# A change to a kernel

A Trainium2 kernel in raw Bass. Each change is traced through the code before it is run; then its result is given, and at the end why.

## The inputs

From the reference program:

~~~python
D_MODEL = 1024
BATCH = 1
SEQ = 512
DEPTH = 2
DEC_BATCH = 8
DEC_SEQ = 4
PAST_LEN = 2048
PAGE_SIZE = 128
HEAD_DIM = 64
N_Q_HEADS = 12
N_KV_HEADS = 4
GQA_GROUP = N_Q_HEADS // N_KV_HEADS
WINDOW = 128
Q_BLOCK = WINDOW
ROPE_THETA = 10000.0
CONV_CH = N_Q_HEADS * HEAD_DIM
CONV_W = 3
N_MEM = 256
N_X_HEADS = 4
X_DIM = N_X_HEADS * HEAD_DIM
D_FF = 4 * D_MODEL
N_MIXERS = 2
N_ATT_LAYERS = (DEPTH + 1) // 2
N_CONV_LAYERS = DEPTH // 2
ATT_IN = N_Q_HEADS * HEAD_DIM + 2 * N_KV_HEADS * HEAD_DIM + X_DIM
CONV_IN = 3 * CONV_CH + X_DIM
MIX_OUT = CONV_CH + X_DIM
EPS = 1e-6
NEG = -1e30
kernel_name = "hybrid_swa_sink_shortconv_memxattn_step"
_drawn_inputs = setup_inputs
def setup_inputs(seed: int = 0) -> dict:
    key = jax.random.key(seed)
    ks = jax.random.split(key, 24)
    f32 = jnp.float32
    def nrm(k, shape, scale=1.0):
        return jax.random.normal(k, shape, f32) * scale
    def gain(k, shape):
        return 1.0 + 0.05 * jax.random.normal(k, shape, f32)
    return {
        "x_prompt": nrm(ks[0], (BATCH, SEQ, D_MODEL)),
        "x_sample": nrm(ks[1], (DEC_BATCH, DEC_SEQ, D_MODEL)),
        "mem_prompt": nrm(ks[2], (BATCH, N_MEM, D_MODEL)),
        "cache_swa_k": nrm(ks[3], (N_ATT_LAYERS, DEC_BATCH, WINDOW, N_KV_HEADS, HEAD_DIM)),
        "cache_swa_v": nrm(ks[4], (N_ATT_LAYERS, DEC_BATCH, WINDOW, N_KV_HEADS, HEAD_DIM)),
        "state_conv": nrm(ks[5], (N_CONV_LAYERS, DEC_BATCH, CONV_W - 1, CONV_CH)),
        "cache_mem_k": nrm(ks[6], (DEPTH, DEC_BATCH, N_MEM, N_X_HEADS, HEAD_DIM)),
        "cache_mem_v": nrm(ks[7], (DEPTH, DEC_BATCH, N_MEM, N_X_HEADS, HEAD_DIM)),
        "norm_mix": gain(ks[8], (DEPTH, D_MODEL)),
        "w_in_att": nrm(ks[9], (N_ATT_LAYERS, D_MODEL, ATT_IN), D_MODEL ** -0.5),
        "q_norm_att": gain(ks[10], (N_ATT_LAYERS, HEAD_DIM)),
        "k_norm_att": gain(ks[11], (N_ATT_LAYERS, HEAD_DIM)),
        "sinks": nrm(ks[12], (N_ATT_LAYERS, N_Q_HEADS), 0.5),
        "w_in_conv": nrm(ks[13], (N_CONV_LAYERS, D_MODEL, CONV_IN), D_MODEL ** -0.5),
        "conv_w": nrm(ks[14], (N_CONV_LAYERS, CONV_W, CONV_CH), CONV_W ** -0.5),
        "norm_mem": gain(ks[15], (DEPTH, D_MODEL)),
        "w_mem_kv": nrm(ks[16], (DEPTH, D_MODEL, 2 * X_DIM), D_MODEL ** -0.5),
        "q_norm_x": gain(ks[17], (DEPTH, HEAD_DIM)),
        "k_norm_x": gain(ks[18], (DEPTH, HEAD_DIM)),
        "w_out": nrm(ks[19], (DEPTH, MIX_OUT, D_MODEL), MIX_OUT ** -0.5),
        "norm_mlp": gain(ks[20], (DEPTH, D_MODEL)),
        "w_up": nrm(ks[21], (DEPTH, D_MODEL, D_FF), D_MODEL ** -0.5),
        "w_down": nrm(ks[22], (DEPTH, D_FF, D_MODEL), D_FF ** -0.5),
    }
def setup_inputs(seed=0):
    import zlib
    import numpy as np
    out = dict(_drawn_inputs(seed))
    spreads = {}
    factors = {'q_norm_att': 5.609, 'sinks': 8.0, 'q_norm_x': 8.0}
    for name, (base, spread) in spreads.items():
        noise = np.random.default_rng([zlib.crc32(name.encode()), seed]).standard_normal(out[name].shape)
        drawn = base * np.exp(spread * noise) if base else spread * noise
        out[name] = __import__('jax').numpy.asarray(drawn.astype(out[name].dtype))
    for name, factor in factors.items():
        out[name] = (out[name] * factor).astype(out[name].dtype)
    return out
~~~

## The kernel

This version passes the check below. Parts that the changes do not touch are left out, as marked.

~~~python
from contextlib import ExitStack
import numpy as np
import concourse.bass as bass
from concourse import mybir
D = 1024
SEQ = 512
SB, ST = 8, 4
NS = SB * ST
NT = SEQ + NS
HALF = NT // 2
KC = D // 128
NMEM = 256
HD = 64
NQH, NKV, NXH = 12, 4, 4
GRP = NQH // NKV
CONVC = NQH * HD // 128
FF = 4 * D
GROUPS = FF // D
WROW = 2 * GRP * ST
PAST = 2048
EPS = 1e-6
NEG = -1e30
SCALE = HD ** -0.5
DUO = 256
Q_MEM, Q_ATT, Q_OUT0 = 0, 2, 5
Q_MLP0 = 7
Q_CONV = Q_MLP0 + 4 * GROUPS
Q_OUT1 = Q_CONV + 5
Q_MLP1 = Q_OUT1 + 2
QUADS = Q_MLP1 + 4 * GROUPS
C_G = 0
C_HG = C_G + 48
C_CW = C_HG + 6
C_SINK = C_CW + 18
C_SROW = C_SINK + 12
C_IDENT = C_SROW + 4
C_ONES = C_IDENT + 128
C_HEAD = C_ONES + 128
C_SWAP = C_HEAD + 128
C_MASKP = C_SWAP + 128
C_MASKS = C_MASKP + 256
C_BLK = C_MASKS + 132
C_ST = C_BLK + 2 * SB
C_EPS = C_ST + 96
C_ZERO = C_EPS + 1
C_N = C_ZERO + 1
def build_kernel(nc, xT, memT, wst, cst, rope, swakT, swav, xkT, xv, yT, o_kp, o_vp, o_cp, o_mk, o_mv,
                 o_ks, o_vs, o_vn, o_cs):
    f32, f32r = mybir.dt.float32, mybir.dt.float32r
    ALU, ACT = mybir.AluOpType, mybir.ActivationFunctionType
    base = [(nc.sbuf_base + 63) // 64 * 64]
    def place(name, shape, dt=f32, at=None):
        size = int(np.prod(shape[1:])) * 4
        where = base[0] if at is None else at
        if at is None:
            base[0] += (size + 31) // 32 * 32
            assert base[0] <= nc.sbuf_usable_end, (name, base[0], nc.sbuf_usable_end)
        return nc.alloc_sbuf_tensor_at(name, shape, dt, offset=where), where
    X, _ = place("x_res", [128, KC, NT])
# ... lines 60 to 65 left out
    z0, _ = place("z0", [128, 12, NT], at=at_act[1])
# ... lines 67 to 76 left out
    NORM_TO = [0, 1, 1, 0]
# ... lines 78 to 84 left out
    tmp, at_tmp = place("tmp", [128, 6, NT])
# ... lines 86 to 88 left out
    con, _ = place("con", [128, C_N])
# ... lines 90 to 105 left out
    cs, _ = place("cs", [128, 2, NT], at=at_pt)
    st, _ = place("st", [128, 3, 5, 4])
    with ExitStack() as ctx:
        def sem(name):
            return ctx.enter_context(nc.semaphore(name))
        zps = [ctx.enter_context(nc.psum_tensor(f"zps{i}", [128, 2, 512], f32)) for i in range(2)]
        tps = ctx.enter_context(nc.psum_tensor("tps", [128, 2, 512], f32))
        ops = ctx.enter_context(nc.psum_tensor("ops", [128, 2, 512], f32))
        w_in = [sem(f"w_in{d}") for d in range(2)]
        w_his = [sem(f"w_his{d}") for d in range(2)]
        w_his_half, w_los_half = sem("w_his_half"), sem("w_los_half")
        w_los = [sem(f"w_los{d}") for d in range(2)]
        z_full = [sem(f"z_full{s}") for s in range(2)]
        z_free = [sem(f"z_free{s}") for s in range(2)]
        ld = {n: sem("ld_" + n) for n in ("con", "con2", "mem0", "mem1", "x", "rope", "kt", "vb", "kx0", "kx1", "vx0", "vx1")}
        m_hi, m_full, m_los = sem("m_hi"), sem("m_full"), [sem(f"m_lo{l}") for l in range(2)]
        a_his, a_los = sem("a_his"), sem("a_los")
        sq_acc, pool_ch = sem("sq_acc"), sem("pool_chain")
        s_full, s_sd, s_rstd = sem("s_full"), sem("s_sd"), sem("s_rstd")
        n_sq, n_ms, n_sd, n_out = (sem("n_" + s) for s in ("sq", "ms", "sd", "out"))
        r_sw, r_sin, r_out = sem("r_sw"), sem("r_sin"), sem("r_out")
        zeroed, kz_rdy = sem("zeroed"), sem("kz_rdy")
        v_t, v_out = sem("v_t"), sem("v_out")
        ch = sem("dve_chain")
        u_sq, u_hi, u_lo = sem("u_sq"), sem("u_hi"), sem("u_lo")
        g_s, g_max, g_sink, g_exp, g_p, g_t, g_pt, g_o, g_ohi, g_olo = (
            sem("g_" + s) for s in ("s", "max", "sink", "exp", "p", "t", "pt", "o", "ohi", "olo"))
        qp_rdy, kt_new = sem("qp_rdy"), sem("kt_new")
        c_o, c_tail, c_hi, c_lo = (sem("c_" + s) for s in ("o", "tail", "hi", "lo"))
        b_out, win_out, vn_out, stored = (sem(s) for s in ("b_out", "win_out", "vn_out", "stored"))
        y_out = sem("y_out")
        ident = con[:, C_IDENT:C_IDENT + 128]
        ones = con[:, C_ONES:C_ONES + 128]
        headones = con[:, C_HEAD:C_HEAD + 128]
        swap = con[:, C_SWAP:C_SWAP + 128]
        eps = con[:, C_EPS:C_EPS + 1]
        def gain(norm, k):
            return con[:, C_G + 8 * norm + k:C_G + 8 * norm + k + 1]
        def hgain(i, a=0, b=128):
            return con[a:b, C_HG + i:C_HG + i + 1]
        def tap(j, c):
            return con[:, C_CW + 6 * j + c:C_CW + 6 * j + c + 1]
        def halves(ap2d):
            return ap2d.rearrange("p (h t) -> p h t", h=2)
        def zp(slot, n=HALF):
            return zps[slot][:, :, 0:n]
        def full(eng, q, p):
            eng.wait_ge(z_full[p % 2], q * 2 + (p // 2 + 1))
        def taken(eng, q, p):
            eng.wait_ge(z_free[p % 2], q * 2 + (p // 2 + 1))
        def next_duo(q, p):
            nq, nd = (q, 1) if p == 0 else (q + 1, 0)
            return None if isinstance(nq, int) and nq >= QUADS else (nq, nd)
        NORMS = [("mem", l, c) for l in range(2) for c in range(2)]
        N_ATT = len(NORMS)
        NORMS += [("att", 0, i) for i in range(8)]
        N_QX = [len(NORMS), len(NORMS) + 2]
        NORMS += [("qx", 0, 8), ("qx", 0, 9), ("qx", 1, 0), ("qx", 1, 1)]
        def norm_cols(n):
            return NMEM if NORMS[n][0] == "mem" else NT
        def norm_src(n):
            kind, l, i = NORMS[n]
            return tmp[:, 4, i * 256:(i + 1) * 256] if kind == "mem" else Zs[l][:, i, :]
        def norm_gain(n):
            kind, l, i = NORMS[n]
            return 4 + l if kind == "mem" else (2 + l if kind == "qx" else (1 if i < 2 else 0))
        def norm_panel(n):
            kind, l, i = NORMS[n]
            q0 = {"mem": l, "att": Q_ATT, "qx": Q_ATT if l == 0 else Q_CONV}[kind]
            return q0 + i // 4, i % 4
        GR = [("swa", blk, kv) for blk in range(SEQ // 128) for kv in ((2, 3, 0, 1) if blk == 1 else range(NKV))]
# ... lines 177 to 181 left out
        def units(j):
            return {"swa": GRP, "xp": 4, "ss": 4, "sx": 1}[GR[j][0]]
        def width(j):
            kind, a, b = GR[j]
            return (128 if a == 0 else 256) if kind == "swa" else (132 if kind == "ss" else 256)
        def first_sink(j):
            kind, a, b = GR[j]
            return {"swa": 3 * b, "ss": NQH}.get(kind)
        def score_cols(j, u):
            if j < 2:
                return ops[:, j, u * 128:(u + 1) * 128]
            s = zps[j % 2] if j < G_L1 else tps
            return s[:, u // 2, (u % 2) * 256:(u % 2) * 256 + width(j)]
        J_SS = GR.index(("ss", 0, 0))
        J_SX = [GR.index(("sx", l, 0)) for l in range(2)]
        WITH_SX = range(J_SX[0] + 1, J_SX[0] + 5)
        assert [GR[j][2] for j in WITH_SX] == [0, 1, 2, 3]
        assert [GR[j][2] for j in (J_SS - 1, J_SS + 1, J_SS + 4, J_SS + 5)] == [3, 2, 1, 0]
        PRODUCT, last_use, prod_need = [], [None, None], {}
        def add_product(key, banks, first=True, last=True):
            if first:
                prod_need[key] = max([last_use[k] for k in banks if last_use[k] is not None], default=None)
            if last:
                for k in banks:
                    last_use[k] = len(PRODUCT)
                PRODUCT.append(key)
# ... lines 208 to 215 left out
        def products_at(j):
            keys = [GR[j]] if GR[j][0] in ("swa", "xp") and GR[j][2] % 2 == 1 or j == J_SX[1] else []
            if j in (J_SS, J_SS + 4):
                keys.append(("ss", 0, (j - J_SS) // 4))
            return [PRODUCT.index(key) for key in keys]
        XCOL = 512 - 16 * SB
        P_L0 = len(PRODUCT) - 3
        def out_of_banks(n):
            return (g_olo, n + 1) if n < P_L0 else (g_ohi, n + 1)
        def with_sx(n):
            return PRODUCT[n] in [GR[j] for j in WITH_SX]
        def product_chunks(n):
            kind, a, b = PRODUCT[n]
            own = list(range(b // 2 * 3, b // 2 * 3 + 3)) + ([6 + b // 2] if with_sx(n) else [])
            return {"swa": own, "xp": (6 + b // 2,), "ss": range(b * 3, b * 3 + 3), "sx": (6, 7)}[kind]
# ... lines 231 to 253 left out
        def at_s(j):
            return 4 + 3 * (j - G_L1)
# ... lines 256 to 258 left out
        def _(sp):
            for i in range(2):
                sp.dma_start(memx[:, 4 * i:4 * i + 4, :], memT[:, 4 * i:4 * i + 4, :]).then_inc(ld[f"mem{i}"], 16)
            for d in range(2):
                sp.dma_start(stage[:, d], wst[d]).then_inc(w_in[d], 16)
            with sp.Fori(1, QUADS) as q:
                for d in range(2):
                    sp.wait_ge(w_los[d], q)
                    sp.dma_start(stage[:, d].rearrange("p k n -> p (k n)"),
                                 wst.rearrange("a p k n -> (a p) (k n)")[bass.ds(q * 256 + d * 128, 128), :]
                                 ).then_inc(w_in[d], 16)
        @block.tensor
        def _(pe):
            tfree, ofree = [None], [None]
            def take(cell):
                if cell[0] is not None:
                    pe.wait_ge(*cell[0])
            def panel(q, p, hi, lo, c0=0, c1=NT, ready=None, guard=True, order=range(KC), between=None):
                d, slot, w = p // 2, p % 2, (p % 2) * 128
                if not guard and p == 0:
# ... lines 279 to 285 left out
                for j, k in enumerate(order):
# ... lines 287 to 293 left out
                    if j == KC - 1:
                        mm.then_inc(z_full[slot], 1)
                    if between is not None:
                        between(j)
            def colsum(n, cols):
                pe.wait_ge(sq_acc, n)
                take(tfree)
                parts = 2 if cols > 512 else 1
                w = cols // parts
                for h in range(parts):
                    mm = pe.matmul(tps[:, h, 0:w], ones, pacc[:, h * w:(h + 1) * w], start=True, stop=True)
                mm.then_inc(s_full, 1)
                tfree[0] = (s_sd, n)
            def headsum(n):
                pe.wait_ge(n_sq, n + 1)
                take(tfree)
                parts = 2 if norm_cols(n) > 512 else 1
                w = norm_cols(n) // parts
                for h in range(parts):
                    mm = pe.matmul(tps[:, h, 0:w], headones, tmp[:, n % 2, h * w:(h + 1) * w], start=True, stop=True)
                mm.then_inc(n_ms, 1)
                tfree[0] = (n_sd, n + 1)
            def swapped(r):
                pe.wait_ge(n_out, N_ATT + r + 1)
                take(ofree)
                for h in range(2):
                    mm = pe.matmul(ops[:, h, 0:HALF], swap, z0[:, r, h * HALF:(h + 1) * HALF], start=True, stop=True)
                mm.then_inc(r_sw, 1)
                ofree[0] = (r_out, r + 1)
            def turn_memv(n):
                l, c = n // 2, n % 2
                taken(pe, Q_MEM + l, 2 + c)
                take(ofree)
                for t in range(2):
                    mm = pe.transpose(ops[:, t, 0:128], tmp[:, 5, c * 256 + t * 128:c * 256 + (t + 1) * 128], ident)
                mm.then_inc(v_t, 1)
                ofree[0] = (v_out, n + 1)
            def turn_v(c):
                taken(pe, Q_ATT + 2, 2 + c)
                take(ofree)
                for t in range(4):
                    pe.transpose(ops[:, 0, t * 128:(t + 1) * 128], z0[:, 10 + c, t * 128:(t + 1) * 128], ident)
                pe.transpose(ops[0:NS, 1, 0:128], z0[:, 10 + c, SEQ:NT], ident).then_inc(v_t, 1)
                ofree[0] = (v_out, 5 + c)
            def scores(j):
                kind, a, b = GR[j]
                if j == 0:
                    take(ofree)
                    ofree[0] = (g_max, 2)
                if j in (2, 3):
                    for p in (2, 3):
                        taken(pe, Q_OUT0 - 1, p)
                if 4 <= j < G_L1:
                    pe.wait_ge(g_max, j - 1)
                if j >= G_L1:
                    take(tfree)
                if j < 4:
                    pe.wait_ge(kz_rdy, 2)
                    pe.wait_ge(r_out, 5 if b < 2 else 8)
                for u in range(units(j)):
                    out = score_cols(j, u)
                    if kind == "swa":
                        mm = pe.matmul(out, z0[:, 2 + (b // 2) * 3 + u, a * 128:(a + 1) * 128],
                                       kz[:, b, max(a - 1, 0) * 128:(a + 1) * 128], start=True, stop=True)
                    elif kind == "xp":
                        pe.wait_ge(n_out, N_QX[a] + 2)
                        mm = pe.matmul(out, Zs[a][:, (8 if a == 0 else 0) + b // 2, u * 128:(u + 1) * 128],
                                       memkz[:, a, b, :], start=True, stop=True)
                    elif kind == "ss":
                        pe.wait_ge(kt_new, 2)
                        pe.wait_ge(qp_rdy, 1)
                        for bb in range(4):
                            at = u * 4 * (128 + WROW) + bb * 128
                            mm = pe.matmul(out, qwin.rearrange("p k r -> p (k r)")[:, at:at + 128],
                                           kt[:, u // 2, u % 2 * 4 + bb, :], start=(bb == 0), stop=(bb == 3))
                    else:
                        pe.wait_ge(qp_rdy, 2 + a)
                        for hb in range(2):
                            pe.wait_ge(ld[f"kx{hb}"], 16 * (a + 1))
                            for hp in range(2):
                                for bb in range(4):
                                    c = (hb * 4 + bb) * 128
                                    mm = pe.matmul(out, (qpad0, qpad1)[a][:, hp, c:c + 128], kxs[hb][:, hp, bb, :],
                                                   start=(hb == 0 and hp == 0 and bb == 0),
                                                   stop=(hb == 1 and hp == 1 and bb == 3))
                mm.then_inc(g_s, 1)
            def turn_p(j):
                pe.wait_ge(g_p, j + 1)
                take(tfree)
                for u in range(units(j)):
                    for t in range(width(j) // 128):
                        mm = pe.transpose(tps[:, t, u * 128:(u + 1) * 128], sm[j % 3][:, u, t * 128:(t + 1) * 128], ident)
                    if GR[j][0] == "ss":
                        mm = pe.transpose(tps[0:NS, 1, u * 128:(u + 1) * 128], sm[j % 3][:, u, 160:192], ident)
                mm.then_inc(g_t, 1)
                tfree[0] = (g_pt, j + 1)
            def values(j):
# ... lines 391 to 413 left out
                if b % 2 == 1:
                    mm.then_inc(g_o, 1)
            def values_ss(hp):
                pe.wait_ge(g_pt, J_SS + 1)
                pe.wait_ge(ld["vb"], 16)
                pe.wait_ge(*out_of_banks(prod_need[("ss", 0, hp)]))
                c0 = hp * SB * WROW
                pe.matmul(ops[:, hp, 0:SB * WROW], vn[0:NS, hp * 128:(hp + 1) * 128],
                          pts[0:NS, 1, c0:c0 + SB * WROW], start=True, stop=False, skip_group_check=True)
                for bb in range(SB):
                    mm = pe.matmul(ops[:, hp, bb * WROW:(bb + 1) * WROW], vb[:, bb, hp * 128:(hp + 1) * 128],
                                   pts[:, 0, c0 + bb * WROW:c0 + (bb + 1) * WROW],
                                   start=False, stop=(bb == SB - 1), skip_group_check=True)
                mm.then_inc(g_o, 1)
            def values_sx(l, samples, hps):
                j = J_SX[l]
# ... lines 430 to 442 left out
            def attention_0():
                for j in range(2, G_L1 + 3):
                    if j < G_L1:
                        scores(j)
                    if j == 2:
                        turn_v(1)
                    if j - 2 < G_L1:
                        turn_p(j - 2)
                    if 0 <= j - 3 < G_L1:
                        values(j - 3)
                    if j - 3 in (J_SS, J_SS + 4):
                        values_ss((j - 3 - J_SS) // 4)
            def out_proj(q0, l, ready, order):
                for m in range(8):
                    if m == 0:
                        panel(q0, 0, *act_hl[l], ready=ready, order=order)
                    else:
                        panel(q0 + m // 4, m % 4, *act_hl[l])
            def mlp_group(q, l, u0, first=None, stat=None):
                for m in range(8):
                    panel(q + m // 4, m % 4, *act_hl[1 - l], ready=first if m == 0 else None)
                    if m == 0 and stat:
                        colsum(stat, NT)
                for m in range(8):
                    panel(q + (2 + m // 4), m % 4, *act_hl[l], ready=(lambda k: (u_lo, u0 + (k + 1))) if m == 0 else None)
            def mlp(q0, l, first, stat):
                mlp_group(q0, l, 32 * l, first, stat)
                with pe.Fori(1, GROUPS) as g:
                    mlp_group(g * 4 + q0, l, g * 8 + 32 * l)
            def normed(n):
                return lambda k: (a_los, 8 * n + k + 1)
# ... lines 474 to 480 left out
                        headsum(2 * l + p - 1)
                    if p == 3:
                        turn_memv(2 * l)
                    if (l, p) == (1, 0):
                        turn_memv(1)
            for i in range(12):
                panel(Q_ATT + i // 4, i % 4, *act_hl[0], ready=normed(0) if i == 0 else None)
                if i == 0:
                    turn_memv(3)
                    colsum(2, NT)
                if 1 <= i <= 10:
                    headsum(N_ATT + i - 1)
                if 2 <= i <= 9:
                    swapped(i - 2)
                if i == 10:
                    scores(0)
                    scores(1)
                if i == 11:
                    turn_v(0)
            attention_0()
            out_proj(Q_OUT0, 0, lambda k: (g_olo, O0_READY[k]), range(KC))
            mlp(Q_MLP0, 0, normed(1), 3)
            def between_sx(k):
                mm = values_sx(1, (k,), (0, 1))
                if k == SB - 1:
                    mm.then_inc(g_o, 1)
            for i in range(20):
                panel(Q_CONV + i // 4, i % 4, *act_hl[1], ready=normed(2) if i == 0 else None,
# ... lines 509 to 524 left out
        def _(dve):
            chained = [0]
            def link(ins):
                chained[0] += 1
                ins.then_inc(ch, 1)
                dve.wait_ge(ch, chained[0])
            def split_lo(q, d):
                dve.wait_ge(w_his[d], q + 1)
                dve.tensor_tensor(w_lo[:, d], stage[:, d], w_hi[:, d].bitcast(f32), ALU.subtract).then_inc(w_los[d], 1)
            def split_next(q, p):
                if p % 2 == 0 and next_duo(q, p):
                    split_lo(*next_duo(q, p))
            def take_scaled(q, p, out, cols=NT):
                full(dve, q, p)
                if cols > 512:
                    ins = dve.tensor_tensor(halves(out), zp(p % 2), halves(rstd[:, :]), ALU.mult)
                else:
                    ins = dve.tensor_tensor(out, zps[p % 2][:, 0, 0:cols], rstd[:, 0:cols], ALU.mult)
                ins.then_inc(z_free[p % 2], 1)
            def inv_rms(n, cols):
                dve.wait_ge(s_sd, n)
                dve.reciprocal(rstd[:, 0:cols], tmp[:, 2, 0:cols]).then_inc(s_rstd, 1)
                dve.wait_ge(s_rstd, n)
            def head_norm(n):
                kind, l, i = NORMS[n]
                cols = norm_cols(n)
                dve.wait_ge(n_sd, n + 1)
                taken(dve, *norm_panel(n))
                link(dve.reciprocal(tmp[:, 3, 0:cols], tmp[:, 2, 0:cols]))
                src = norm_src(n)
                if kind == "mem":
                    dve.wait_ge(zeroed, 1)
                    for hf in range(2):
                        r = slice(64 * hf, 64 * hf + 64)
                        ins = dve.scalar_tensor_tensor(out=memkz[r, l, 2 * i + hf, :], in0=src[r],
                                                       scalar=hgain(norm_gain(n), r.start, r.stop),
                                                       in1=tmp[r, 3, 0:cols], op0=ALU.mult, op1=ALU.mult)
                else:
                    ins = dve.scalar_tensor_tensor(out=src, in0=src, scalar=hgain(norm_gain(n)), in1=tmp[:, 3, :],
                                                   op0=ALU.mult, op1=ALU.mult)
                ins.then_inc(n_out, 1)
            def rotary_sin(r):
                dve.wait_ge(r_sw, r + 1)
                if r:
                    dve.wait_ge(r_out, r)
                dve.tensor_tensor(halves(tmp[:, 5, :]), ops[:, :, 0:HALF], halves(cs[:, 1, :]), ALU.mult).then_inc(r_sin, 1)
            def spread_keys(r):
                dve.wait_ge(r_out, r + 1)
                dve.wait_ge(zeroed, 2)
                for hf in range(2):
                    s = slice(64 * hf, 64 * hf + 64)
                    ins = dve.tensor_copy(kz[s, 2 * r + hf, :], z0[s, r, 0:SEQ])
                ins.then_inc(kz_rdy, 1)
            def turned_memv(n):
                l, c = n // 2, n % 2
                dve.wait_ge(v_t, n + 1)
                dve.tensor_copy(memv[:, l, :, c * 128:(c + 1) * 128], ops[:, :, 0:128]).then_inc(v_out, 1)
            def norm_lo(n, k, norm):
                dve.wait_ge(a_his, 8 * n + k + 1)
                hi, lo = act_hl[NORM_TO[n]]
                dve.scalar_tensor_tensor(out=lo[:, k, :], in0=X[:, k, :], scalar=gain(norm, k),
                                         in1=hi[:, k, :].bitcast(f32), op0=ALU.mult, op1=ALU.subtract).then_inc(a_los, 1)
            def residual(q, m):
                p = m % 4
                full(dve, q + m // 4, p)
                dve.wait_ge(z_free[p % 2], (q + m // 4) * 2 + p // 2)
                dve.tensor_tensor(halves(X[:, m, :]), zp(p % 2), halves(X[:, m, :]), ALU.add).then_inc(z_free[p % 2], 1)
            def maxes(j):
                kind, a, b = GR[j]
                n, w = units(j), width(j)
                dve.wait_ge(g_s, j + 1)
                if j >= 3:
                    dve.wait_ge(g_t, j - 2)
                n0 = first_sink(j)
                for u in range(n):
                    if kind == "swa":
                        mask = con[:, C_MASKP + 256 - w:C_MASKP + 256]
                    elif kind == "ss":
                        mask = con[:, C_MASKS:C_MASKS + 132]
                    else:
                        mask = con[:, C_ZERO:C_ZERO + 1].broadcast_to([128, w])
                    first = 3.0e38 if n0 is None else nsink[:, n0 + u:n0 + u + 1]
                    ins = dve.tensor_tensor_reduce(out=sm[j % 3][:, u, 0:w], in0=score_cols(j, u), in1=mask, scale=-SCALE, scalar=first,
                                                   op0=ALU.add, op1=ALU.min, accum_out=st[:, j % 3, 0, u:u + 1])
                ins.then_inc(g_max, 1)
                if n0 is not None:
                    dve.wait_ge(g_max, j + 1)
                    dve.tensor_tensor(st[:, j % 3, 2, 0:n], st[:, j % 3, 0, 0:n], nsink[:, n0:n0 + n],
                                      ALU.subtract).then_inc(g_sink, 1)
# ... lines 614 to 631 left out
            def product_lo(n):
                dve.wait_ge(g_ohi, n + 1)
                hi, lo = act_hl[0]
                for dst, src in product_parts(n):
                    ins = dve.tensor_tensor(dst(lo, 0), src, dst(hi, 0).bitcast(f32), ALU.subtract)
                ins.then_inc(g_olo, 1)
            def attention_0():
                for j in range(2, G_L1 + 4):
                    if j < G_L1:
                        maxes(j)
                    if 0 <= j - 4 < G_L1:
                        for n in products_at(j - 4):
                            product_lo(n)
                    if j - 1 < G_L1:
                        normalise(j - 1)
            def out_proj(q0, n, norm):
                for m in range(8):
                    split_next(q0 + m // 4, m % 4)
                    residual(q0, m)
                    taken(dve, q0 + m // 4, m % 4)
                    norm_lo(n, m, norm)
            def hidden_lo(l, u, m):
                dve.wait_ge(u_hi, u + 1)
                hi, lo = act_hl[l]
                dve.tensor_tensor(lo[:, m, :], tmp[:, 3 + m % 2, :], hi[:, m, :].bitcast(f32),
                                  ALU.subtract).then_inc(u_lo, 1)
            def mlp_group(q, l, u0, first=False, stat=None, then=None):
                for m in range(8):
# ... lines 660 to 665 left out
                    dve.scalar_tensor_tensor(out=halves(tmp[:, m % 2, :]), in0=zp(m % 2), scalar=0.0,
                                             in1=halves(rstd[:, :]), op0=ALU.max, op1=ALU.mult).then_inc(z_free[m % 2], 1)
                    if m >= 1:
                        hidden_lo(l, u0 + (m - 1), m - 1)
# ... lines 670 to 676 left out
            def mlp(q0, l, stat, then):
                mlp_group(q0, l, 32 * l, first=l == 0, stat=stat)
                with dve.Fori(1, GROUPS - 1) as g:
                    mlp_group(g * 4 + q0, l, g * 8 + 32 * l)
                mlp_group(q0 + 4 * (GROUPS - 1), l, 32 * l + 8 * (GROUPS - 1), then=then)
            def memory_lo(k):
                l, cols = 0, slice(0, NMEM)
                dve.wait_ge(m_hi, k + 1)
                dve.scalar_tensor_tensor(out=act_hl[1][1][:, k, cols], in0=memx[:, k, :], scalar=gain(4 + l, k),
                                         in1=act_hl[1][0][:, k, cols].bitcast(f32), op0=ALU.mult,
                                         op1=ALU.subtract).then_inc(m_los[l], 1)
# ... lines 688 to 698 left out
            for l in range(2):
                for p in range(4):
                    q = Q_MEM + l
                    if (l, p) != (0, 0):
                        split_next(q, p)
                    take_scaled(q, p, tmp[:, 4 + p // 2, (p % 2) * 256:(p % 2) * 256 + 256], NMEM)
                    norm_lo(0, 4 * l + p, 0)
                    if p in (1, 2):
                        head_norm(2 * l + p - 1)
                    if p == 3:
                        turned_memv(2 * l)
                    if (l, p) == (1, 0):
                        turned_memv(1)
            dve.wait_ge(ld["rope"], 16)
            dve.wait_ge(ld["con2"], 16)
            for i in range(12):
                q, p = Q_ATT + i // 4, i % 4
                split_next(q, p)
                if i == 0:
                    turned_memv(3)
                    inv_rms(2, NT)
                take_scaled(q, p, z0[:, i, :])
                if 2 <= i <= 9:
                    rotary_sin(i - 2)
                if 1 <= i <= 10:
                    head_norm(N_ATT + i - 1)
                if i in (3, 4):
                    spread_keys(i - 3)
                if i == 10:
                    maxes(0)
                    maxes(1)
                if i == 11:
                    normalise(0)
            attention_0()
            dve.wait_ge(b_out, 16)
            out_proj(Q_OUT0, 1, 2)
            mlp(Q_MLP0, 0, 3, (2, 1))
            for i in range(20):
                q, p = Q_CONV + i // 4, i % 4
                split_next(q, p)
# ... lines 739 to 742 left out
                else:
# ... lines 744 to 767 left out
                    if what == 2:
                        dve.tensor_tensor(oconv[:, c, :], tmp[:, 4, :], tmp[:, 0, :], ALU.mult).then_inc(c_o, 1)
                if i in (1, 2):
                    head_norm(N_QX[1] + i - 1)
# ... lines 772 to 785 left out
        def _(act):
            sd_free = [None]
            def copy(out, in_, **kw):
                return act.activation(out, in_, ACT.Copy, **kw)
            def split_hi(q, d, first=False):
                act.wait_ge(w_in[d], q * 16 + 16)
                if not first:
                    act.wait_ge(z_full[1], q * 2 + (d - 1))
                copy(w_hi[:, d], stage[:, d]).then_inc(w_his[d], 1)
            def split_next(q, p):
                if p % 2 == 0 and next_duo(q, p):
                    split_hi(*next_duo(q, p), first=isinstance(q, int) and next_duo(q, p)[0] == 0)
            def root(src, dst, mean_of, sem_in, n, sem_out, free):
                act.wait_ge(sem_in, n)
                if sd_free[0]:
                    act.wait_ge(*sd_free[0])
                act.activation(dst, src, ACT.Sqrt, bias=eps, scale=1.0 / mean_of).then_inc(sem_out, 1)
                sd_free[0] = free
            def root_tokens(n, cols):
                src, dst = (tps[:, :, 0:HALF], halves(tmp[:, 2, :])) if cols > 512 else (tps[:, 0, 0:cols], tmp[:, 2, 0:cols])
                root(src, dst, D, s_full, n, s_sd, (s_rstd, n))
            def root_heads(n):
                cols = norm_cols(n)
                src, dst = (tps[:, :, 0:HALF], halves(tmp[:, 2, :])) if cols > 512 else (tps[:, 0, 0:cols], tmp[:, 2, 0:cols])
                root(src, dst, HD, n_ms, n + 1, n_sd, (n_out, n + 1))
            def square(n):
                taken(act, *norm_panel(n))
                if n >= 2:
                    act.wait_ge(n_ms, n - 1)
                act.activation(tmp[:, n % 2, 0:norm_cols(n)], norm_src(n), ACT.Square).then_inc(n_sq, 1)
            def norm_hi(n, k, norm):
                copy(act_hl[NORM_TO[n]][0][:, k, :], X[:, k, :], scale=gain(norm, k)).then_inc(a_his, 1)
            def exps(j):
                b, n, w = j % 3, units(j), width(j)
                act.wait_ge(g_max, j + 1)
                for u in range(n):
                    ins = act.activation(sm[b][:, u, 0:w], sm[b][:, u, 0:w], ACT.Exp, bias=st[:, b, 0, u:u + 1],
                                         scale=-1.0, accum_out=st[:, b, 1, u:u + 1])
                if first_sink(j) is not None:
                    act.wait_ge(g_sink, sum(first_sink(i) is not None for i in range(j + 1)))
                    ins = act.activation(st[:, b, 2, 0:n], st[:, b, 2, 0:n], ACT.Exp)
                ins.then_inc(g_exp, 1)
# ... lines 828 to 843 left out
            def product_out(n):
                act.wait_ge(g_o, n + 1)
                if n == P_L0:
                    act.wait_ge(vn_out, 32)
                for dst, src in product_parts(n):
                    ins = copy(dst(act_hl[0][0], 0) if n < P_L0 else dst(ocross, 6), src)
                ins.then_inc(g_ohi, 1)
            def turned_v(c):
                act.wait_ge(v_t, 5 + c)
                copy(vp[:, :, c * 128:(c + 1) * 128], ops[:, 0, :].rearrange("p (t d) -> p t d", t=4))
                copy(vn[0:NS, c * 128:(c + 1) * 128], ops[0:NS, 1, 0:128]).then_inc(v_out, 1)
            def attention_0():
                for j in range(2, G_L1 + 3):
                    if j == 2:
                        turned_v(1)
                    if j - 2 < G_L1:
                        probs_out(j - 2)
                    if j < G_L1:
                        exps(j)
                    if 0 <= j - 3 < G_L1:
                        for n in products_at(j - 3):
                            product_out(n)
            def out_proj(q0, n, norm):
                for m in range(8):
                    split_next(q0 + m // 4, m % 4)
                    taken(act, q0 + m // 4, m % 4)
                    norm_hi(n, m, norm)
            def mlp_group(q, l, u0, first=False, stat=None, then=None, last=False):
                for m in range(8):
# ... lines 873 to 876 left out
                    if m >= 2 or not first:
                        act.wait_ge(u_lo, u0 + (m - 1))
                    act.activation(tmp[:, 3 + m % 2, :], tmp[:, m % 2, :], ACT.Square).then_inc(u_sq, 1)
                    act.wait_ge(u_sq, u0 + (m + 1))
                    copy(act_hl[l][0][:, m, :], tmp[:, 3 + m % 2, :]).then_inc(u_hi, 1)
                for m in range(8):
                    split_next(q + (2 + m // 4), m % 4)
                    if then is not None:
                        taken(act, q + 2 + m // 4, m % 4)
                        norm_hi(then[0], m, then[1])
                    if last:
                        taken(act, q + 2 + m // 4, m % 4)
                        act.dma_start(yT[:, m, :], X[:, m, :]).then_inc(y_out, 16)
            def mlp(q0, l, stat, then, last):
                mlp_group(q0, l, 32 * l, first=l == 0, stat=stat)
                with act.Fori(1, GROUPS - 1) as g:
                    mlp_group(g * 4 + q0, l, g * 8 + 32 * l)
                mlp_group(q0 + 4 * (GROUPS - 1), l, 32 * l + 8 * (GROUPS - 1), then=then, last=last)
            def memory_hi(l, k):
                copy(act_hl[1][0][:, k, l * NMEM:(l + 1) * NMEM], memx[:, k, :], scale=gain(4 + l, k)).then_inc(m_hi, 1)
            act.dma_start(con[:, 0:C_IDENT], cst[:, 0:C_IDENT]).then_inc(ld["con"], 16)
            def memory_full(k):
                act.wait_ge(sq_acc, 1)
                copy(msq[:, k, :], memx[:, k, :], scale=gain(5, k)).then_inc(m_full, 1)
            act.wait_ge(ld["con"], 16)
            act.wait_ge(ld["mem0"], 16)
            for k in range(4):
                memory_hi(0, k)
            act.wait_ge(ld["mem1"], 16)
            act.dma_start(con[:, C_IDENT:C_N], cst[:, C_IDENT:C_N]).then_inc(ld["con2"], 16)
            act.dma_start(X[:, :, :], xT).then_inc(ld["x"], 16)
            act.dma_start(cs[:, :, :], rope).then_inc(ld["rope"], 16)
            for k in range(4, KC):
                memory_hi(0, k)
# ... lines 911 to 914 left out
            memory_hi(1, 1)
            split_hi(0, 1, first=True)
            act.wait_ge(ld["con2"], 16)
            memory_full(0)
# ... lines 919 to 923 left out
            act.wait_ge(ld["x"], 16)
            for l in range(2):
                for p in range(4):
                    if (l, p) != (0, 0):
                        split_next(Q_MEM + l, p)
                    norm_hi(0, 4 * l + p, 0)
                    if p < 2:
                        square(2 * l + p)
                    if p in (1, 2):
                        root_heads(2 * l + p - 1)
            for i in range(12):
                split_next(Q_ATT + i // 4, i % 4)
                if i == 0:
                    root_tokens(2, NT)
                if i < 10:
                    square(N_ATT + i)
                if 1 <= i <= 10:
                    root_heads(N_ATT + i - 1)
                if i == 10:
                    exps(0)
                    exps(1)
                if i == 11:
                    turned_v(0)
            attention_0()
            act.wait_ge(b_out, 16)
# ... lines 949 to 977 left out
        def _(pool):
            n_chain = [0]
            def link(ins):
                n_chain[0] += 1
                ins.then_inc(pool_ch, 1)
                pool.wait_ge(pool_ch, n_chain[0])
# ... lines 984 to 998 left out
            def spread_queries(src, dst):
                for h in range(4):
                    r = slice(64 * (h % 2), 64 * (h % 2) + 64)
                    ins = pool.tensor_copy(dst[r, h // 2, :].rearrange("p (b r) -> p b r", r=144)[:, :, h * 4:h * 4 + 4],
                                           src(h // 2)[r, SEQ:NT].rearrange("p (b t) -> p b t", b=SB))
                ins.then_inc(qp_rdy, 1)
# ... lines 1005 to 1009 left out
            for n in (4, 2):
                link(pool.tensor_tensor(msq[:, 0:n, :], msq[:, 0:n, :], msq[:, n:2 * n, :], ALU.add))
            pool.tensor_tensor(pacc[:, 0:NMEM], msq[:, 0, :], msq[:, 1, :], ALU.add).then_inc(sq_acc, 1)
            for k in range(KC):
                pool.wait_ge(m_full, k + 1)
                pool.tensor_tensor(act_hl[1][1][:, k, NMEM:2 * NMEM], msq[:, k, :],
                                   act_hl[1][0][:, k, NMEM:2 * NMEM].bitcast(f32), ALU.subtract).then_inc(m_los[1], 1)
            pool.wait_ge(ld["x"], 16)
            sum_squares(2, X, NT, lambda k: None)
            pool.dma_start(vb[:, :, :], swav).then_inc(ld["vb"], 16)
            for l in range(2):
                pool.wait_ge(m_los[l], KC)
            pool.wait_ge(m_hi, 16)
            pool.dma_start(kt[:, :, :, 0:128], swakT).then_inc(ld["kt"], 16)
            for p in (2, 3):
                full(pool, Q_ATT - 1, p)
            pool.memset(kz[:, :, :], 0.0).then_inc(zeroed, 1)
            pool.wait_ge(ld["rope"], 16)
            for r in range(8):
                if r:
                    pool.wait_ge(r_out, r)
                pool.wait_ge(n_out, N_ATT + r + 1)
                link(pool.tensor_tensor(tmp[:, 4, :], z0[:, r, :], cs[:, 0, :], ALU.mult))
                pool.wait_ge(r_sin, r + 1)
                pool.tensor_tensor(z0[:, r, :], tmp[:, 4, :], tmp[:, 5, :], ALU.add).then_inc(r_out, 1)
            pool.wait_ge(r_out, 8)
            pool.wait_ge(ld["kt"], 16)
            for hp in range(2):
                pool.tensor_copy(kt[:, hp, :, 128:132], z0[:, hp, SEQ:NT].rearrange("p (b t) -> p b t", b=SB)).then_inc(kt_new, 1)
            pool.wait_ge(n_out, N_QX[0] + 2)
            link(pool.memset(qwin[:, :, :], 0.0))
            for c in range(6):
                for hf in range(2):
                    r, at = slice(64 * hf, 64 * hf + 64), (hf * GRP + c % GRP) * ST
                    ins = pool.tensor_copy(qwin[r, c // GRP * SB:(c // GRP + 1) * SB, at:at + ST],
                                           z0[r, 2 + c, SEQ:NT].rearrange("p (b t) -> p b t", b=SB))
            ins.then_inc(qp_rdy, 1)
            pool.wait_ge(kt_new, 2)
            pool.dma_start(o_ks, kt[:, :, :, ST:132]).then_inc(win_out, 16)
            pool.dma_start(o_kp, z0[:, 0:2, SEQ - 128:SEQ]).then_inc(b_out, 16)
            pool.wait_ge(ld["vb"], 16)
            pool.dma_start(o_vs.rearrange("b s d -> s b d"), vb[ST:128, :, :]).then_inc(win_out, 16)
# ... lines 1052 to 1061 left out
            for l in range(2):
                if l == 1:
                    pool.wait_ge(n_out, N_QX[1] + 2)
                    link(pool.memset(qpad1[:, :, :], 0.0))
                    spread_queries(lambda hp: z1[:, hp, :], qpad1)
# ... lines 1067 to 1087 left out
def kernel(**inputs):
# ... lines 1089 to 1091 left out
    def duos(w):
        return w.reshape(KC, 128, -1, DUO).transpose(2, 1, 0, 3)
    def feat(a):
        return a.reshape(-1, KC, 128).transpose(2, 1, 0)
# ... lines 1096 to 1102 left out
    def mlp(l):
        for g in range(GROUPS):
            parts.append(x["w_up"][l][:, g * D:(g + 1) * D])
            parts.append(x["w_down"][l][g * D:(g + 1) * D])
# ... lines 1107 to 1116 left out
    con = np.zeros((128, C_N), np.float32)
# ... lines 1118 to 1120 left out
    heads = [x["q_norm_att"][0], x["k_norm_att"][0], x["q_norm_x"][0], x["q_norm_x"][1], x["k_norm_x"][0], x["k_norm_x"][1]]
    for i, g in enumerate(heads):
        con[:, C_HG + i] = np.tile(g, 2)
    con[:, C_CW:C_CW + 18] = x["conv_w"][0].reshape(3, CONVC, 128).transpose(2, 0, 1).reshape(128, 18)
    con[:, C_SINK:C_SINK + 12] = x["sinks"][0][None, :]
    row = np.arange(128) % WROW // ST
    for u in range(4):
        con[:, C_SROW + u] = x["sinks"][0].reshape(NKV, GRP)[u // 2 * 2 + row // GRP, row % GRP]
    p = np.arange(128)
    con[:, C_IDENT:C_IDENT + 128] = np.eye(128)
    con[:, C_ONES:C_ONES + 128] = 1.0
    con[:, C_HEAD:C_HEAD + 128] = p[:, None] // HD == p[None, :] // HD
    con[:, C_SWAP:C_SWAP + 128] = p[:, None] == (p[None, :] ^ (HD // 2))
    key = np.arange(256)[None, :]
    con[:, C_MASKP:C_MASKP + 256] = np.where((key > p[:, None]) & (key <= p[:, None] + 128), 0.0, NEG / SCALE)
    t, key = (p % ST)[:, None], np.arange(132)[None, :]
    con[:, C_MASKS:C_MASKS + 132] = np.where((key > t) & (key <= t + 128), 0.0, NEG / SCALE)
    for half in range(2):
        con[:, C_BLK + half * SB:C_BLK + (half + 1) * SB] = p[:, None] // WROW + 4 * half == np.arange(SB)[None, :]
    con[:, C_ST:C_ST + 96] = x["state_conv"][0].reshape(SB, 2, CONVC, 128).transpose(3, 2, 0, 1).reshape(128, 96)
    con[:, C_EPS] = EPS
    half = HD // 2
    inv = (np.float32(10000.0) ** (-np.arange(half, dtype=np.float32) * np.float32(2.0) / np.float32(HD))).astype(np.float32)
    pos = np.concatenate([np.arange(SEQ), np.tile(PAST + np.arange(ST), SB)]).astype(np.float32)
    ang = (pos[:, None] * inv[None, :]).astype(np.float32)
    cos, sin = np.cos(ang).T, np.sin(ang).T
    rope = np.stack([np.tile(cos, (4, 1)), np.concatenate([-sin, sin, -sin, sin])], axis=1).astype(np.float32)
    kc = x["cache_swa_k"][0].transpose(2, 3, 0, 1).reshape(2, 128, SB, 128).transpose(1, 0, 2, 3)
    vc = x["cache_swa_v"][0].reshape(SB, 128, NKV * HD).transpose(1, 0, 2)
    xk = x["cache_mem_k"].reshape(2, 2, 4, NMEM, 2, 128).transpose(0, 1, 5, 4, 2, 3)
    xv = x["cache_mem_v"].reshape(2, 2, 4, 2, 128, NXH * HD).transpose(0, 1, 4, 3, 2, 5)
    feeds = {
        "xT": feat(np.concatenate([x["x_prompt"][0], x["x_sample"].reshape(NS, D)])),
# ... lines 1154 to 1164 left out
    for name, a in feeds.items():
        arrays[name] = np.ascontiguousarray(a, dtype=a.dtype)
        aps[name] = nc.dram_tensor(name, arrays[name].shape, f32, kind="ExternalInput").ap()
    for name, shape in outs.items():
        aps[name] = nc.dram_tensor(name, shape, f32, kind="ExternalOutput").ap()
# ... lines 1170 to 1179 left out
    cs = r["o_cs"].transpose(2, 3, 1, 0).reshape(1, SB, 2, cc)
# ... lines 1181 to 1183 left out
~~~

## The check

Each version is built for the chip and then run in the instruction-level simulator with its race detector on. The run must end, and the outputs must be finite and agree with the reference within bounds. A version can fail by a data race, a semaphore race, a deadlock, NaN or inf, wrong values, a read of memory that it has not written, or a refusal by the build. The simulator fills memory that was never written with NaN and refuses most reads of bytes that still belong to an earlier tile.

## Change 1, to the kernel above

~~~diff
--- before.py
+++ after.py
@@ -36,8 +36,7 @@
 C_IDENT = C_SROW + 4
 C_ONES = C_IDENT + 128
 C_HEAD = C_ONES + 128
-C_SWAP = C_HEAD + 128
-C_MASKP = C_SWAP + 128
+C_MASKP = C_HEAD + 128
 C_MASKS = C_MASKP + 256
 C_BLK = C_MASKS + 132
 C_ST = C_BLK + 2 * SB
@@ -123,7 +122,7 @@
         sq_acc, pool_ch = sem("sq_acc"), sem("pool_chain")
         s_full, s_sd, s_rstd = sem("s_full"), sem("s_sd"), sem("s_rstd")
         n_sq, n_ms, n_sd, n_out = (sem("n_" + s) for s in ("sq", "ms", "sd", "out"))
-        r_sw, r_sin, r_out = sem("r_sw"), sem("r_sin"), sem("r_out")
+        r_sw, r_out = sem("r_sw"), sem("r_out")
         zeroed, kz_rdy = sem("zeroed"), sem("kz_rdy")
         v_t, v_out = sem("v_t"), sem("v_out")
         ch = sem("dve_chain")
@@ -137,7 +136,6 @@
         ident = con[:, C_IDENT:C_IDENT + 128]
         ones = con[:, C_ONES:C_ONES + 128]
         headones = con[:, C_HEAD:C_HEAD + 128]
-        swap = con[:, C_SWAP:C_SWAP + 128]
         eps = con[:, C_EPS:C_EPS + 1]
         def gain(norm, k):
             return con[:, C_G + 8 * norm + k:C_G + 8 * norm + k + 1]
@@ -313,13 +311,6 @@
                     mm = pe.matmul(tps[:, h, 0:w], headones, tmp[:, n % 2, h * w:(h + 1) * w], start=True, stop=True)
                 mm.then_inc(n_ms, 1)
                 tfree[0] = (n_sd, n + 1)
-            def swapped(r):
-                pe.wait_ge(n_out, N_ATT + r + 1)
-                take(ofree)
-                for h in range(2):
-                    mm = pe.matmul(ops[:, h, 0:HALF], swap, z0[:, r, h * HALF:(h + 1) * HALF], start=True, stop=True)
-                mm.then_inc(r_sw, 1)
-                ofree[0] = (r_out, r + 1)
             def turn_memv(n):
                 l, c = n // 2, n % 2
                 taken(pe, Q_MEM + l, 2 + c)
@@ -490,8 +481,6 @@
                     colsum(2, NT)
                 if 1 <= i <= 10:
                     headsum(N_ATT + i - 1)
-                if 2 <= i <= 9:
-                    swapped(i - 2)
                 if i == 10:
                     scores(0)
                     scores(1)
@@ -563,11 +552,6 @@
                     ins = dve.scalar_tensor_tensor(out=src, in0=src, scalar=hgain(norm_gain(n)), in1=tmp[:, 3, :],
                                                    op0=ALU.mult, op1=ALU.mult)
                 ins.then_inc(n_out, 1)
-            def rotary_sin(r):
-                dve.wait_ge(r_sw, r + 1)
-                if r:
-                    dve.wait_ge(r_out, r)
-                dve.tensor_tensor(halves(tmp[:, 5, :]), ops[:, :, 0:HALF], halves(cs[:, 1, :]), ALU.mult).then_inc(r_sin, 1)
             def spread_keys(r):
                 dve.wait_ge(r_out, r + 1)
                 dve.wait_ge(zeroed, 2)
@@ -718,12 +702,10 @@
                     turned_memv(3)
                     inv_rms(2, NT)
                 take_scaled(q, p, z0[:, i, :])
-                if 2 <= i <= 9:
-                    rotary_sin(i - 2)
                 if 1 <= i <= 10:
                     head_norm(N_ATT + i - 1)
-                if i in (3, 4):
-                    spread_keys(i - 3)
+                if i in (5, 6):
+                    spread_keys(i - 5)
                 if i == 10:
                     maxes(0)
                     maxes(1)
@@ -895,6 +877,12 @@
             def memory_hi(l, k):
                 copy(act_hl[1][0][:, k, l * NMEM:(l + 1) * NMEM], memx[:, k, :], scale=gain(4 + l, k)).then_inc(m_hi, 1)
             act.dma_start(con[:, 0:C_IDENT], cst[:, 0:C_IDENT]).then_inc(ld["con"], 16)
+            def swapped(r):
+                act.wait_ge(n_out, N_ATT + r + 1)
+                if r >= 2:
+                    act.wait_ge(r_out, r - 1)
+                for to in range(0, 128, 32):
+                    act.dma_start(tmp[to:to + 32, 4 + r % 2, :], z0[to ^ 32:(to ^ 32) + 32, r, :]).then_inc(r_sw, 16)
             def memory_full(k):
                 act.wait_ge(sq_acc, 1)
                 copy(msq[:, k, :], memx[:, k, :], scale=gain(5, k)).then_inc(m_full, 1)
@@ -933,6 +921,8 @@
                         root_heads(2 * l + p - 1)
             for i in range(12):
                 split_next(Q_ATT + i // 4, i % 4)
+                if 2 <= i <= 9:
+                    swapped(i - 2)
                 if i == 0:
                     root_tokens(2, NT)
                 if i < 10:
@@ -1026,12 +1016,11 @@
             pool.memset(kz[:, :, :], 0.0).then_inc(zeroed, 1)
             pool.wait_ge(ld["rope"], 16)
             for r in range(8):
-                if r:
-                    pool.wait_ge(r_out, r)
-                pool.wait_ge(n_out, N_ATT + r + 1)
-                link(pool.tensor_tensor(tmp[:, 4, :], z0[:, r, :], cs[:, 0, :], ALU.mult))
-                pool.wait_ge(r_sin, r + 1)
-                pool.tensor_tensor(z0[:, r, :], tmp[:, 4, :], tmp[:, 5, :], ALU.add).then_inc(r_out, 1)
+                pool.wait_ge(r_sw, 64 * (r + 1))
+                z, other = z0[:, r, :], tmp[:, 4 + r % 2, :]
+                pool.tensor_tensor(z, z, cs[:, 0, :], ALU.mult)
+                link(pool.tensor_tensor(other, other, cs[:, 1, :], ALU.mult))
+                pool.tensor_tensor(z, z, other, ALU.add).then_inc(r_out, 1)
             pool.wait_ge(r_out, 8)
             pool.wait_ge(ld["kt"], 16)
             for hp in range(2):
@@ -1130,7 +1119,6 @@
     con[:, C_IDENT:C_IDENT + 128] = np.eye(128)
     con[:, C_ONES:C_ONES + 128] = 1.0
     con[:, C_HEAD:C_HEAD + 128] = p[:, None] // HD == p[None, :] // HD
-    con[:, C_SWAP:C_SWAP + 128] = p[:, None] == (p[None, :] ^ (HD // 2))
     key = np.arange(256)[None, :]
     con[:, C_MASKP:C_MASKP + 256] = np.where((key > p[:, None]) & (key <= p[:, None] + 128), 0.0, NEG / SCALE)
     t, key = (p % ST)[:, None], np.arange(132)[None, :]
~~~

### Trace

1. Hunks in order.
 - The constants drop `C_SWAP`; `C_MASKP` and everything after it move down by 128 columns of `con`.
 - Semaphore `r_sin` goes and `r_sw` stays. The `swap` view goes.
 - PE loses `swapped(r)` (a matmul into `ops`, the wait on `n_out`, the `ofree` update) and its call at i = 2..9.
 - DVE loses `rotary_sin` (waits on `r_sw` and `r_out`, a read of `ops`, a write of `tmp[:, 5]`). `spread_keys` moves from i = 3, 4 to i = 5, 6.
 - ACT gains `swapped(r)`: four DMAs `z0[.., r, :]` -> `tmp[.., 4 + r % 2, :]`, each adding 16 to `r_sw`, called at i = 2..9.
 - The Pool loop waits on `r_sw` at 64(r+1) and does two multiplies and one add.
 - The host drops the swap matrix.

2. Do the constants stay consistent? Host and device both use the `C_` names, and `C_N` follows the chain. The `con` loads use `0:C_IDENT` and `C_IDENT:C_N`, so they cover the moved columns. Nothing printed still names `C_SWAP`, `swap` or `r_sin`. The tile shrinks by 512 bytes per partition, so space closes.

3. Is the permutation the same? The old matrix had ones at p == q ^ 32. The new loop takes to = 0, 32, 64, 96 with sources 32, 0, 96, 64: rows 0..31 of `tmp` get rows 32..63 of `z0`, and so on. The rope's second row is -sin, sin, -sin, sin, as before. Pool computes z*cos + other*sin. The arithmetic agrees. Each DMA moves [32, 544] float32 to [32, 544] float32, SBUF to SBUF, partitions on dim 0, with no cast. ACT may issue it.

4. PE waits removed with `swapped`: `n_out` for r = 0..7 and `take(ofree)`, plus `ofree` = (`r_out`, 8). What does `scores(0)` now take? The last setter is `turn_memv(3)` with `(v_out, 4)`, and DVE's `turned_memv(3)` produces that at i = 0. `scores(0)` and `scores(1)` also have `pe.wait_ge(kz_rdy, 2)` and `pe.wait_ge(r_out, 5 if b < 2 else 8)`. Group b = 0, 1 at block 0 reads z0 chunks 2..4, i.e. r = 2..4, so `r_out` 5 covers them. Keys come through `kz`, covered by `kz_rdy`. No `ops` reader from the rotary remains. This closes.

5. DVE waits removed: `r_sw`, `r_out`. `spread_keys(0)` at i = 5 has `dve.wait_ge(r_out, 1)`; `spread_keys(1)` at i = 6 waits for 2. Both come before `maxes(0)` at i = 10, so `kz_rdy` reaches 2 before PE's scores can feed it.

6. Can it deadlock? ACT at i = 2 waits `n_out` >= N_ATT + 1 = 5. DVE gives it in `head_norm(4)` at i = 1, which needs `n_sd` from ACT's `root_heads(4)` at i = 1, earlier in ACT's order. Middle trip, i = 6, r = 4: `n_out` 9 from DVE i = 5, before `spread_keys(0)` there, and `r_out` 3, which needs r = 0..2, copied at i = 2..4. Last trip, i = 9, r = 7: `n_out` 12 from DVE i = 8, `r_out` 6, copied up to i = 7. DVE's `spread_keys(1)` at i = 6 needs r = 1, copied at ACT i = 3. No cycle.

7. First write of `tmp[:, 4]` and `[:, 5]`: do memory-phase readers remain? Those rows held the memory projections. Row 4's readers are `square` and `head_norm` for n = 0..3, all before `n_out` 5. Row 5 is read by `turn_memv`; DVE waits `v_t` 4 in `turned_memv(3)` at i = 0, before `head_norm(4)` at i = 1. So `n_out` 5 orders both. Whether another buffer lies on `tmp` is in left-out lines; rows 4 and 5 remain in use until `r_out` 8, as they were.

8. Buffer reuse: `swapped(r)` for r >= 2 has `act.wait_ge(r_out, r - 1)`. For r = 2 that is `r_out` >= 1, so Pool's trip 0 is finished with row 4. For r = 7 it is 6, so trip 5 is finished with row 5. Reuse closes.

9. Pool's unlinked first multiply: is z complete before the add? The wait follows the second multiply. The Trainium skill's GPSIMD page says a core begins an instruction after finishing its own share of the previous one, and the add reads the same partitions that core wrote. Completion of the second on all eight cores implies the first's shares were done. `spread_queries` likewise signals only its last copy. The first multiply overwrites `z0[:, r]`, which the four DMAs read; it depends on `r_sw` >= 64(r+1) meaning those four have landed.

10. Does it mean that? By hand for r = 0 and 1. ACT i = 2 issues four DMAs, which will bring `r_sw` to 64. ACT i = 3 runs `swapped(1)`: its only wait is `n_out` >= 6, since r >= 2 is false. `n_out` 6 is DVE's `head_norm(5)` at i = 2, which depends on ACT's `root_heads(5)` and on PE, and on none of the first four DMAs. Thus four more DMAs, worth another 64, can be in flight together with the first four. Pool waits for 64. Increments from r = 1 can fill in for a missing increment of r = 0, for example 48 + 16.

11. Does a later wait separate them? For r = 2, `r_out` >= 1 proves trip 0 passed its wait, but not that r = 1 has landed; so r = 1 and r = 2 overlap while Pool waits for 128. For r = 7, `r_out` >= 6 covers r = 0..5; r = 6 may be open while Pool waits for 448. DVE's `spread_keys(0)` and `spread_keys(1)` ask only `r_out` 1 and 2, at i = 5 and 6. No wait on `r_sw` stands between two `swapped` calls. The overlap is allowed at every trip.

12. Does the shared ACT queue save it? The skill's DMA page says completion is not FIFO per issuing engine, and that with two DMAs in flight on one semaphore the wait can pass before the earlier one has fully landed; it calls for one semaphore per in-flight slot. Here two slots (rows 4 and 5) share `r_sw`. Four DMAs of one r sharing it would be harmless, since their total is awaited. The printed kernel elsewhere keeps slots apart: `w_in[d]` is per slot, with `w_los[d]` before the refill.

13. Consequence if it passes early: Pool multiplies `z0[:, r]` in place while a DMA still reads it, and reads `tmp` rows not yet landed. In ordinary timing a panel's many matmuls separate the calls, so values may well come out right; the ambiguity itself is in the ordering on every schedule.

14. Weighing. Layout, permutation, PE and DVE waits, reuse and liveness close. The open fault is `pool.wait_ge(r_sw, 64 * (r + 1))`, which increments of `swapped(r + 1)` can meet. The data race of step 13 is only its consequence. The forecast is a semaphore race at `r_sw`; the remaining doubt is whether the detector treats one queue's DMAs as completing in order.

Verdict before the run: it fails with a semaphore race (chance of passing: 17 in 100).

### Result

The version failed with a semaphore race.

~~~text
SemaphoreRace: Activation (I-8486) increments semaphore 139:r_sw from 64 to 80 and is not ordered after Pool (I-9612)'s wait for it >= 64, which can be met by Activation (I-8475) (incremented it to 16), Activation (I-8476) (incremented it to 32), Activation (I-8477) (incremented it to 48), Activation (I-8478) (incremented it to 64) and also by Activation (I-8476) (incremented it to 32), Activation (I-8477) (incremented it to 48), Activation (I-8478) (incremented it to 64) and this update: on hardware the wait may pass after either.
~~~

## Trying a fix

Steps 10 to 12 found this fault. The message's `r_sw` increments 16 to 64 (I-8475 to I-8478) are `swapped(0)`, and I-8486, from 64 to 80, begins `swapped(1)`. I-9612 is Pool's wait at r = 0. A repair must give each of rows 4 and 5 its own semaphore.

~~~diff
--- before.py
+++ after.py
@@ -123,5 +123,5 @@
         s_full, s_sd, s_rstd = sem("s_full"), sem("s_sd"), sem("s_rstd")
         n_sq, n_ms, n_sd, n_out = (sem("n_" + s) for s in ("sq", "ms", "sd", "out"))
-        r_sw, r_out = sem("r_sw"), sem("r_out")
+        r_sw, r_out = [sem(f"r_sw{s}") for s in range(2)], sem("r_out")
         zeroed, kz_rdy = sem("zeroed"), sem("kz_rdy")
         v_t, v_out = sem("v_t"), sem("v_out")
@@ -883,5 +883,5 @@
                     act.wait_ge(r_out, r - 1)
                 for to in range(0, 128, 32):
-                    act.dma_start(tmp[to:to + 32, 4 + r % 2, :], z0[to ^ 32:(to ^ 32) + 32, r, :]).then_inc(r_sw, 16)
+                    act.dma_start(tmp[to:to + 32, 4 + r % 2, :], z0[to ^ 32:(to ^ 32) + 32, r, :]).then_inc(r_sw[r % 2], 16)
             def memory_full(k):
                 act.wait_ge(sq_acc, 1)
@@ -1017,5 +1017,5 @@
             pool.wait_ge(ld["rope"], 16)
             for r in range(8):
-                pool.wait_ge(r_sw, 64 * (r + 1))
+                pool.wait_ge(r_sw[r % 2], 64 * (r // 2 + 1))
                 z, other = z0[:, r, :], tmp[:, 4 + r % 2, :]
                 pool.tensor_tensor(z, z, cs[:, 0, :], ALU.mult)
~~~

Each semaphore gets 64 per use and ends at 256. The next use of a slot, `swapped(r + 2)`, waits for `r_out` at r + 1, so its increments follow Pool's wait for r. The semaphore total equals the original's, since `r_sin` is gone. The remaining risk is a second fault that this one hid, most likely at Pool's unlinked first multiply, whose completion rests on the linked second one; same-core order should cover it. Chance of passing: 87 in 100.

The patched version passed the check.

The run confirms that the two-semaphore patch passes the check; the patched version was not run on a chip. It cures the fault and gives up nothing: the copies for r and r + 1 may still overlap. "A repair must give each of rows 4 and 5 its own semaphore" is too strong. A wait for `r_out` at r before `swapped(r)` would also order the increments, at the cost of that overlap; it was not tried.

## Why change 1 failed

The deciding rule is on the Trainium skill's DMA page: two DMAs in flight on one semaphore can satisfy a wait before the earlier one has landed. Before the change one PE instruction signalled each r, and `take(ofree)` held `swapped(r)` until `r_out` had reached r. On a chip, Pool in the failing version could read `tmp` rows not yet filled or overwrite `z0[:, r]` under a DMA's read; not run.

The trace in hindsight. The forecast was right. Steps 10 to 12 decided it, and "48 + 16" is the sum in the message, three old increments plus one new. Step 6's values recount correctly: `n_out` 9 and `r_out` 3 at i = 6, `n_out` 12 and `r_out` 6 at i = 9. Step 11's 128 and 448 are also right. Step 7 left open whether another buffer lies on `tmp`, because those lines are omitted. The result settles step 14's doubt: the checker does not assume that DMAs of one queue finish in order. Step 9's unlinked first multiply also stands in the patched version, which passed the simulator; that says nothing about the chip.

To carry over. When an instruction that signalled in order is replaced by DMAs over two alternating buffers, check whether the next buffer's DMAs can be issued before the consumer's wait has passed. If they can, and nothing orders them after the landing of the DMAs that the wait counts either, a cumulative count on one shared semaphore is ambiguous: give each buffer its own, or hold the next DMAs until that wait has passed or the counted increments have all arrived.
